# A change to a kernel

A Trainium2 kernel in Tile for eight cores. Each change is traced through the code before it is run; then its result is given, and at the end why.

## The inputs

From the reference program:

~~~python
D_MODEL = 2048
BATCH = 1
SEQ = 256
DEPTH = 2
CHUNK = 64
N_GROUPS = 4
W_G = D_MODEL // N_GROUPS
D_MIX = N_GROUPS * W_G
GMLP_BLOCK = 128
GMLP_HEADS = 4
GMLP_HEAD_DIM = W_G // GMLP_HEADS
MLA_NOPE = 128
MLA_ROPE = 64
MLA_V = 128
MLA_HEADS = W_G // MLA_V
Q_LORA = 3 * D_MODEL // 16
KV_LORA = D_MODEL // 8
ROPE_THETA = 10000.0
Q_BLOCK = 128
SCONV_K = 3
CONF_K = 31
D_FF = 11 * D_MODEL // 4
FFN_K = 3
LN_EPS = 1e-5
RMS_EPS = 1e-6
ALPHA = (2.0 * DEPTH) ** 0.25
BETA = (8.0 * DEPTH) ** -0.25
IN_WIDTHS = (2 * W_G, Q_LORA, KV_LORA, MLA_ROPE, W_G, W_G, W_G, 2 * W_G)
IN_COLS = sum(IN_WIDTHS)
IN_SPLITS = tuple(sum(IN_WIDTHS[:i + 1]) for i in range(len(IN_WIDTHS) - 1))
kernel_name = "hybrid_headgroup_streaming_encoder"
~~~

The reference program's inputs, by name, type and shape, before any split over the cores:

~~~text
x: bfloat16 [1, 256, 2048]
c: bfloat16 [1, 2048]
w_mod: bfloat16 [2, 2048, 12288]
b_mod: bfloat16 [2, 12288]
w_in: bfloat16 [2, 2048, 4288]
gmlp_ln_g: bfloat16 [2, 512]
gmlp_ln_b: bfloat16 [2, 512]
gmlp_w_s: bfloat16 [2, 4, 128, 128]
gmlp_b_s: bfloat16 [2, 4, 128]
mla_q_norm: bfloat16 [2, 384]
mla_w_uq: bfloat16 [2, 384, 768]
mla_kv_norm: bfloat16 [2, 256]
mla_w_ukv: bfloat16 [2, 256, 1024]
sconv_w: bfloat16 [2, 3, 512]
conf_w_dw: bfloat16 [2, 31, 512]
conf_b_dw: bfloat16 [2, 512]
conf_ln_g: bfloat16 [2, 512]
conf_ln_b: bfloat16 [2, 512]
w_out: bfloat16 [2, 2048, 2048]
post_mix_g: bfloat16 [2, 2048]
post_mix_b: bfloat16 [2, 2048]
ffn_w_up: bfloat16 [2, 2048, 11264]
ffn_w_conv: bfloat16 [2, 3, 5632]
ffn_b_conv: bfloat16 [2, 5632]
ffn_w_down: bfloat16 [2, 5632, 2048]
post_ffn_g: bfloat16 [2, 2048]
post_ffn_b: bfloat16 [2, 2048]
~~~

## The kernel

This version passes the check below. Parts that the changes do not touch are left out, as marked.

~~~python
import math
import numpy as np
import concourse.bass as bass
from concourse import mybir
BF = mybir.dt.bfloat16
FH = mybir.dt.float16
F32 = mybir.dt.float32
ALU = mybir.AluOpType
ACT = mybir.ActivationFunctionType
AX = mybir.AxisListType
ALL = ("core_a", "core_b", "hbm")
HEAD = ("core_a", "core_b")
GROUPS = [list(range(8))]
D = 2048
T = 128
NH = 2
DEPTH = 2
ALPHA = (2.0 * DEPTH) ** 0.25
GC = 0.7978845608028654
NEG = -1e30
def input_shard_spec():
    last8 = (None, ALL)
# ... lines 23 to 43 left out
def _tables():
# ... lines 45 to 50 left out
    cs = np.concatenate([cos, cos, -sin, sin], 0)
    rope = np.concatenate([c4, s4, cs], 1).astype(np.float32)
    perm = np.zeros((128, 8, 128), np.float32)
    for m in range(64):
        for dst, src in ((m, m), (64 + m, (m + 32) % 64)):
            perm[96 + src % 8, src // 8, dst] = 1.0
    ident = np.eye(128, dtype=np.float32)
    mask = np.zeros((128, 256), np.float32)
# ... lines 59 to 62 left out
    sel[64:96, 1] = 1.0 / 256
    sel[0:64, 2] = 1.0 / 512
    sel[0, 3] = 0.0
    sel[:, 4] = 1.0
    f32 = np.concatenate([rope, ident], 1)
    b16 = np.concatenate([ident, perm.reshape(128, 1024), mask, sel], 1)
    return f32, b16
class K:
    pass
def kernel(tc, ins, outs):
    nc = tc.nc
    out = outs[0]
    f32np, b16np = _tables()
    tabf_d = nc.inline_tensor(f32np, name="tabf")
    tabb_d = nc.inline_tensor(b16np, name="tabb")
    pid = nc.sync.partition_id()
    V, S, P, PE = nc.vector, nc.scalar, nc.gpsimd, nc.tensor
    import contextlib
    with contextlib.ExitStack() as es:
        cp = es.enter_context(tc.sbuf_pool(name="cp", bufs=1))
        wp = es.enter_context(tc.sbuf_pool(name="wp", bufs=1))
        ap_ = es.enter_context(tc.sbuf_pool(name="ap", bufs=2))
        psb = es.enter_context(tc.psum_pool(name="psb", bufs=4))
        pss = es.enter_context(tc.psum_pool(name="pss", bufs=4))
        def ct(shape, dt, name):
            return cp.tile(shape, dt, name=name)
        def at(shape, dt, tag, bufs=1):
            return ap_.tile(shape, dt, name=tag, tag=tag, bufs=bufs)
        def big(shape=(128, 512), dt=F32):
            return psb.tile(list(shape), dt, name="big", tag="big")
        def small(shape, dt=F32):
            return pss.tile(list(shape), dt, name="small", tag="small")
        S.preload_act_table_set("natural_log_exp_and_others")
        def collect(dst, src, pat, stream, kind="repeat"):
            with tc.collective(
                replica_groups=GROUPS, shared_outs=[dst], sems=1, stream=stream
            ) as cc:
                (rs,) = cc.sems
                inc = cc.remote_dma_broadcast_einops(dst, src, remote_sem=rs, **{kind: pat})
                cc.wait_inc(rs, inc, acquire=[dst])
        wloads = []
        def wdma(o, i):
            ins_ = nc.sync.dma_start(out=o, in_=i)
            if len(wloads) >= 3:
                tc.add_manual_dep(
                    ins_.ins,
                    wloads[-3].ins.name,
                    mybir.DependencyInfo(mybir.DependencyClass.Sync, mybir.DependencyReason.DATA),
                    reason="window",
                )
            wloads.append(ins_)
            return ins_
        cT = ct([128, 16], BF, "cT")
        nc.sync.dma_start(out=cT[:], in_=ins["c"][0].rearrange("(p k) -> p k", k=16))
        xin = ct([128, 2, 256], BF, "xin")
        nc.sync.dma_start(out=xin[:], in_=ins["x"][0].rearrange("(h p) d -> p h d", p=128))
        modw = {}
        def load_mod(l, m):
            v = ins["w_mod"][l].rearrange("(p k) c -> p k c", k=16)
            modw[l, m] = []
            for q in range(2):
                w = wp.tile([128, 8, 256], BF, name="wmod", tag="wmod", bufs=3)
                wdma(w[:], v[:, 8 * q : 8 * q + 8, bass.ds(pid * 256 + m * 2048, 256)])
                modw[l, m].append(w)
        tabb = ct([128, 128 + 1024 + 256 + 8], BF, "tabb")
        P.dma_start(out=tabb[:], in_=tabb_d[:, :])
        tabf = ct([128, 896], F32, "tabf")
        S.dma_start(out=tabf[:], in_=tabf_d[:, :])
        C4, S4, CS = tabf[:, 0:256], tabf[:, 256:512], tabf[:, 512:768]
        identf = tabf[:, 768:896]
        identb = tabb[:, 0:128]
        perm = tabb[:, 128:1152].rearrange("p (r m) -> p r m", r=8)
        mkq, mkk = tabb[:, 1152:1280], tabb[:, 1280:1408]
        selb = tabb[:, 1408:1416]
        load_mod(0, 0)
        load_mod(0, 1)
        vr = ct([20, 256], BF, "vr")
        spid = S.partition_id()
        for l in range(2):
            S.dma_start(
                out=vr[6 * l : 6 * l + 6, :],
                in_=ins["b_mod"][l].rearrange("(m c) -> m c", m=6)[:, bass.ds(spid * 256, 256)],
            )
        for i, nm in enumerate(["post_mix_g", "post_mix_b", "post_ffn_g", "post_ffn_b"]):
            S.dma_start(out=vr[12 + 2 * i : 14 + 2 * i, :], in_=ins[nm][:, :])
        cr = ct([72, 128], BF, "cr")
        V.memset(cr[:], 0.0)
        for l in range(2):
            S.dma_start(out=cr[31 * l : 31 * l + 31, 0:64], in_=ins["conf_w_dw"][l])
            S.dma_start(out=cr[31 * l + 28 : 31 * l + 31, 64:128], in_=ins["sconv_w"][l])
        for i, nm in enumerate(["gmlp_ln_g", "conf_b_dw", "conf_ln_g", "conf_ln_b"]):
            S.dma_start(out=cr[62 + 2 * i : 64 + 2 * i, 0:64], in_=ins[nm][:, :])
        fr = ct([8, 704], BF, "fr")
        for l in range(2):
            S.dma_start(out=fr[3 * l : 3 * l + 3, :], in_=ins["ffn_w_conv"][l])
        S.dma_start(out=fr[6:8, :], in_=ins["ffn_b_conv"][:, :])
        ws_in = ct([128, 2, 128], BF, "ws_in")
        for l in range(2):
            S.dma_start(out=ws_in[:, l, :], in_=ins["gmlp_w_s"][l, 0])
        bsr = ct([128, 2, 128], BF, "bsr")
        V.memset(bsr[:], 0.0)
        S.dma_start(out=bsr[0:1, :, :], in_=ins["gmlp_b_s"][:, 0, :].unsqueeze(0))
        gb_b = ct([128, 2, 64], BF, "gb_b")
        S.dma_start(out=gb_b[:], in_=ins["gmlp_ln_b"][:, :].unsqueeze(0).broadcast_to([128, 2, 64]))
        gn = ct([128, 2, 8], BF, "gn")
        V.memset(gn[:], 0.0)
        for l in range(2):
            S.dma_start(out=gn[0:48, l, :], in_=ins["mla_q_norm"][l].rearrange("(r p) -> p r", p=48))
            S.dma_start(out=gn[64:96, l, :], in_=ins["mla_kv_norm"][l].rearrange("(r p) -> p r", p=32))
        w_in_t, w_o_t, w_q_t, w_k_t = [], [], [], []
        def load_win(l):
            w = wp.tile([128, 16, 552], BF, name="win", tag="win", bufs=1)
            V.memset(w[:, :, 496:512], 0.0)
            v = ins["w_in"][l].rearrange("(k p) c -> p k c", p=128)
            segs = [
                (448, 1024, 48, 48), (512, 1408, 32, 32), (544, 1664, 8, 8),
                (0, 0, 64, 64), (64, 1728, 64, 64), (128, 3776, 64, 64), (192, 2240, 64, 64),
                (256, 3264, 64, 64), (320, 2752, 64, 64), (384, 512, 64, 64),
            ]
            for dst, base, mul, n in segs:
                wdma(w[:, :, dst : dst + n], v[:, :, bass.ds(pid * mul + base, n)])
            w_in_t.append(w)
        def load_mla(l):
            wq = wp.tile([128, 8, 384], FH, name="wq", tag="wq", bufs=1)
            wk = wp.tile([128, 8, 192], FH, name="wk", tag="wk", bufs=1)
            wr = wp.tile([128, 8, 192], BF, name="wr", tag="wr", bufs=1)
            V.memset(wq[:], 0.0)
            V.memset(wk[:], 0.0)
            v = ins["mla_w_uq"][l].rearrange("(r p) c -> p r c", p=48)
            wdma(wr[0:48], v)
            kv = ins["mla_w_ukv"][l].rearrange("(r p) c -> p r c", p=32)
            h = pid // 2
            wdma(wr[64:96, :, 0:128], kv[:, :, bass.ds(h * 256, 128)])
            wdma(wr[64:96, :, 128:192], kv[:, :, bass.ds(h * 128 + pid * 64 + 128, 64)])
            g = gn[0:48, l, :].unsqueeze(2).broadcast_to([48, 8, 192])
            V.tensor_tensor(wq[0:48, :, 0:192], wr[0:48], g, ALU.mult)
            gk = gn[64:96, l, :].unsqueeze(2).broadcast_to([32, 8, 192])
            V.tensor_tensor(wk[64:96, :, :], wr[64:96, :, :], gk, ALU.mult)
            V.tensor_copy(wq[0:48, :, 192:256], wq[0:48, :, 128:192])
            for o in (256, 320):
                V.tensor_copy(wq[0:48, :, o : o + 32], wq[0:48, :, 160:192])
                V.tensor_copy(wq[0:48, :, o + 32 : o + 64], wq[0:48, :, 128:160])
            w_q_t.append(wq)
            w_k_t.append(wk)
        def load_wout(l):
            w = wp.tile([128, 8, 2, 256], BF, name="wo", tag="wo", bufs=1)
            for j, half, grp in ((0, 0, 0), (0, 1, 2), (1, 0, 3), (1, 1, 1)):
                wdma(
                    w[64 * half : 64 * half + 64, :, j, :],
                    ins["w_out"][l, 512 * grp : 512 * grp + 512, :].rearrange("(r p) c -> p r c", p=64),
                )
            w_o_t.append(w)
        def load_up(l):
            v = ins["ffn_w_up"][l].rearrange("(k p) c -> p k c", p=128)
            ch = []
            for q in range(4):
                w = wp.tile([128, 4, 2, 704], BF, name="wup", tag="wup", bufs=4)
                for g in range(2):
                    wdma(w[:, :, g, :], v[:, 4 * q : 4 * q + 4, bass.ds(pid * 704 + g * 5632, 704)])
                ch.append(w)
            return ch
        def combine_up(ch):
            w = wp.tile([128, 16, 2, 64], BF, name="wcomb", tag="wcomb", bufs=1)
            for q in range(4):
                V.tensor_copy(w[:, 4 * q : 4 * q + 4, :, :], ch[q][:, :, :, 640:704])
            return w
        wd_last = ct([128, 2048], BF, "wdl")
        P.memset(wd_last[64:128, :], 0.0)
        def load_down(l):
            v = ins["ffn_w_down"][l]
            ch = []
            for q in range(5):
                w = wp.tile([128, 2048], BF, name="wdn", tag="wdn", bufs=5)
                wdma(w[:], v[128 * q : 128 * q + 128, :])
                ch.append(w)
            wdma(wd_last[0:64, :], v[640:704, :])
            ch.append(wd_last)
            return ch
        def transpose(dst_ps, src, kpart):
            PE.transpose(dst_ps, src, identb[0:kpart, 0:kpart])
        identh = ct([128, 128], FH, "identh")
        V.tensor_copy(identh[:], identb)
        eps_ln = ct([128, 1], F32, "eps_ln")
        V.memset(eps_ln[:], 1e-5)
        eps_rms = ct([128, 1], F32, "eps_rms")
        V.memset(eps_rms[:], 1e-6)
        ones_b = ct([128, 128], BF, "ones_b")
        V.memset(ones_b[:], 1.0)
        vcol = ct([128, 2, 20], F32, "vcol")
        pv = small([128, 2, 32], BF)
        for j in range(2):
            transpose(pv[:, j, 0:20], vr[:, 128 * j : 128 * j + 128], 20)
        V.tensor_copy(vcol[:], pv[:, :, 0:20])
        ccol = ct([128, 72], F32, "ccol")
        pc = small([128, 72], BF)
        transpose(pc[:], cr[0:72, :], 72)
        V.tensor_copy(ccol[:], pc[:])
        ccolb = ct([128, 64], BF, "ccolb")
        V.tensor_copy(ccolb[:], pc[:, 0:64])
        fcol = ct([128, 6, 8], F32, "fcol")
        V.memset(fcol[:], 0.0)
        pf = small([128, 6, 8], BF)
        for i in range(6):
            n = 128 if i < 5 else 64
            transpose(pf[0:n, i, :], fr[:, 128 * i : 128 * i + n], 8)
        V.tensor_copy(fcol[:, 0:5, :], pf[:, 0:5, :])
        V.tensor_copy(fcol[0:64, 5, :], pf[0:64, 5, :])
        ce = ct([128, 16], F32, "ce")
        S.activation(ce[:], cT[:], ACT.Exp, scale=-1.0)
        V.tensor_scalar(ce[:], ce[:], 1.0, None, ALU.add)
        V.reciprocal(ce[:], ce[:])
        V.tensor_tensor(ce[:], cT[:], ce[:], ALU.mult)
        cact = ct([128, 16, 2], BF, "cact")
        V.tensor_copy(cact[:, :, 0], ce[:])
        V.tensor_tensor(cact[:, :, 1], ce[:], cact[:, :, 0], ALU.subtract)
        wsT = ct([128, 2, 128], BF, "wsT")
        pw = small([128, 2, 128], BF)
        for l in range(2):
            transpose(pw[:, l, :], ws_in[:, l, :], 128)
        V.tensor_copy(wsT[:], pw[:])
        V.memset(wsT[64:128, :, 0:64], 0.0)
# ... lines 284 to 287 left out
        for l in range(2):
            pt = small([64, 128])
            PE.matmul(pt[:], gb_b[:, l, :], wsT[:, l, :], start=True, stop=False)
            PE.matmul(pt[:], one0[:], bsr[:, l, :], start=False, stop=True)
            V.tensor_copy(trow[0:64, l, :], pt[:])
        cd = []
        def build_taps(l):
            t_ = wp.tile([128, 31, 128], BF, name="cd", tag="cd", bufs=1)
            V.tensor_tensor(
                t_[:],
                identb.unsqueeze(1).broadcast_to([128, 31, 128]),
                ccolb[:, 31 * l : 31 * l + 31].unsqueeze(2).broadcast_to([128, 31, 128]),
                ALU.mult,
            )
            cd.append(t_)
        build_taps(0)
        wst = {}
        for n, (l, nm) in enumerate([(0, "mix"), (0, "ffn"), (1, "mix"), (1, "ffn")]):
            g = vcol[:, :, 12 + l if nm == "mix" else 16 + l]
            b = vcol[:, :, 14 + l if nm == "mix" else 18 + l]
            t_ = ct([128, 2, 8], BF, f"wst{n}")
            inv = 1.0 / D
            V.memset(t_[:, :, 0:1], inv)
            V.tensor_scalar(t_[:, :, 1], g, inv, None, ALU.mult)
            V.scalar_tensor_tensor(t_[:, :, 2], g, inv, g, ALU.mult, ALU.mult)
            V.scalar_tensor_tensor(t_[:, :, 3], g, inv, b, ALU.mult, ALU.mult)
            V.tensor_scalar(t_[:, :, 4], b, inv, None, ALU.mult)
            V.scalar_tensor_tensor(t_[:, :, 5], b, inv, b, ALU.mult, ALU.mult)
            wst[l, nm] = t_
        xh = [ct([128, 30 + 256], FH, f"xh{l}") for l in range(2)]
        gbuf = [ct([128, 6, 2 + 256], FH, "gb")] * 2
        kT = [ct([128, 256], FH, f"kT{l}") for l in range(2)]
        krT = [ct([128, 256], FH, f"krT{l}") for l in range(2)]
        vT = [ct([128, 2, 128], FH, f"vT{l}") for l in range(2)]
# ... lines 322 to 324 left out
        P.memset(gbuf[0][:, :, 0:2], 0.0)
        vn = [ct([128, 128], FH, f"vn{h}") for h in range(2)]
        hid = [ct([128, 6, T], BF, f"hid{h}") for h in range(2)]
        for h in range(2):
# ... lines 329 to 331 left out
        def mod_part(l, ms):
            pm = small([128, len(ms), 2, 2])
            for a, m in enumerate(ms):
                w = modw[l, m]
                for j in range(2):
                    for k in range(16):
                        PE.matmul(
                            pm[:, a, j, :], w[k // 8][:, k % 8, 128 * j : 128 * j + 128], cact[:, k, :],
                            start=(k == 0), stop=(k == 15),
                        )
            for a, m in enumerate(ms):
                t_ = ct([128, 2], F32, f"mod{l}_{m}")
                bias = vcol[:, :, 6 * l + m]
                V.scalar_tensor_tensor(t_[:], pm[:, a, :, 0], 1.0 if m in (1, 2, 4, 5) else 0.0, bias, ALU.add, ALU.add)
                V.tensor_tensor(t_[:], t_[:], pm[:, a, :, 1], ALU.add)
                mod[l, m] = t_
        def rstd(dst, negvar, eps):
            n = dst.shape[1]
            lnv = at([128, n], F32, "lnv", 4)
            S.activation(lnv[:], negvar, ACT.Ln, scale=-1.0, bias=eps)
            S.activation(dst, lnv[:], ACT.Exp, scale=-0.5)
        def bcast_rows(ps, cols):
            for i, c in enumerate(cols):
                PE.matmul(ps[:, i, :], c.broadcast_to([128, 128]), identf, start=True, stop=True)
        hall = [ct([128, 16, T], FH, f"hall{h}") for h in range(2)]
        yall = [ct([128, 16, T], FH, f"yall{h}") for h in range(2)]
        rsum = [yall[h][:].rearrange("p (r j) t -> p r (j t)", j=2) for h in range(2)]
# ... lines 359 to 362 left out
        def norm(h, z, post, pre):
# ... lines 364 to 416 left out
            if post:
# ... lines 418 to 424 left out
                for j in range(2):
                    V.tensor_scalar(x1[:, j, :], n[:, j, :], post[0][:, j : j + 1], post[1][:, j : j + 1], ALU.mult, ALU.add)
            if not pre:
                return x1
            pb2 = small([128, 2, 128])
            bcast_rows(pb2, list(pre_c))
            bc = lambda p, i: p[:, i : i + 1, :].broadcast_to([128, 2, T])
            m = at([128, 2, T], F32, "m")
            V.tensor_tensor(m[:], x1[:], bc(pb2, 0), ALU.mult)
            V.tensor_tensor(m[:], m[:], bc(pb2, 1), ALU.add)
            hm = at([128, 2, T], FH, f"hm{h}")
            for j in range(2):
                V.tensor_scalar(hm[:, j, :], m[:, j, :], pre[0][:, j : j + 1], pre[1][:, j : j + 1], ALU.mult, ALU.add)
            collect(hall[h][:].rearrange("p (r j) t -> p r (j t)", j=2), hm[:].rearrange("p j t -> p (j t)"), "R p f -> S p R f", f"h{h}")
            a = at([128, 2, T], F32, f"ax{h}")
            S.mul(a[:], x1[:], ALPHA)
            ax[h] = a
            return x1
        def sigm(dst, e):
            V.tensor_scalar(dst, e, 1.0, None, ALU.add)
            V.reciprocal(dst, dst)
        def gelu(src, n, tag, h):
            a = at([128, n], F32, f"ga{tag}{h}")
            b = at([128, n], F32, f"gb{tag}{h}")
            p = src.shape[0]
            A, B = a[0:p, :], b[0:p, :]
            S.activation(A, src, ACT.Square)
            V.tensor_scalar(A, A, 2 * GC * 0.044715, 2 * GC, ALU.mult, ALU.add)
            V.tensor_tensor(A, A, src, ALU.mult)
            S.activation(A, A, ACT.Exp, scale=-1.0)
            sigm(A, A)
            V.tensor_tensor(B, src, A, ALU.mult)
            return B
        def mixers(l, h):
            t0 = T * h
            H, W = hall[h], w_in_t[l]
            def proj(dst, lo, n):
                for k in range(16):
                    PE.matmul(dst, W[:, k, lo : lo + n], H[:, k, :], start=(k == 0), stop=(k == 15))
            pl = big([104, T])
            proj(pl[:], 448, 104)
            lm = at([128, T], FH, f"lm{h}")
            S.copy(lm[0:104, :], pl[:])
            collect(lall[h][0:104], lm[0:104, :], "R p f -> S p R f", f"l{h}")
            m2 = big([128, T])
            proj(m2[:], 128, 128)
            m3 = big([128, T])
            proj(m3[:], 256, 128)
            pvv = small([128, 64])
            for k in range(16):
                PE.matmul(pvv[:], H[:, k, :], W[:, k, 384:448], start=(k == 0), stop=(k == 15))
            m1 = big([128, T])
            proj(m1[:], 0, 128)
            sg = at([128, T], F32, "sg")
            S.activation(sg[0:64, :], m2[0:64, :], ACT.Exp, scale=-1.0)
            S.copy(sg[64:128, :], m2[64:128, :])
            sigm(sg[0:64, :], sg[0:64, :])
            V.tensor_tensor(xh[l][:, 30 + t0 : 30 + t0 + T], sg[:], m3[:], ALU.mult)
            gv = gelu(pvv[:], 64, "v", h)
            cs = at([128, 4], F32, f"cs{h}")
            jk = at([128, 64], F32, "jk")
            S.activation(jk[:], gv, ACT.Copy, scale=1.0 / 512, accum_out=cs[:, 0:1])
            S.activation(jk[:], gv, ACT.Square, scale=512.0**-0.5, accum_out=cs[:, 1:2])
            pcv = small([128, T])
            for k in range(31):
                PE.matmul(pcv[:], cd[l][:, k, :], xh[l][:, t0 + k : t0 + k + T], start=(k == 0), stop=(k == 30))
            Y = at([128, 2, T], FH, f"Y{h}")
            sb = at([128, T], F32, "sb")
            S.copy(sb[64:128, :], m1[64:128, :])
            yd = at([128, T], FH, f"yd{h}")
            S.activation(yd[:], pcv[:], ACT.Identity, bias=ccol[:, 64 + l : 65 + l])
            yq = at([128, T], BF, "yq")
            S.activation(yq[:], yd[:], ACT.Square)
# ... lines 498 to 504 left out
            LA = lall[h]
# ... lines 506 to 519 left out
            wq, wk = w_q_t[l], w_k_t[l]
            def lat(dst, w, lo, n=128):
                for R in range(8):
                    PE.matmul(dst, w[0:104, R, lo : lo + n], LA[0:104, R, :], start=(R == 0), stop=(R == 7))
# ... lines 524 to 572 left out
            V.tensor_tensor(nv[:, 0:2], s2[:, :, 0], s2[:, :, 0], ALU.mult)
            V.tensor_tensor(nv[:, 2:4], nv[:, 0:2], s2[:, :, 1], ALU.subtract)
            rstd(nv[:, 4:6], nv[:, 2:4], eps_ln[:])
            V.scalar_tensor_tensor(nv[:, 6:8], s2[:, :, 0], -1.0, nv[:, 4:6], ALU.mult, ALU.mult)
            V.tensor_scalar(vn[h][:, 0:64], gv, nv[:, 4:5], nv[:, 6:7], ALU.mult, ALU.add)
            pcb = small([128, 2, 128])
            bcast_rows(pcb, [nv[:, 5:6], nv[:, 7:8]])
            pmx = small([128, T])
            PE.matmul(pmx[:], vn[h][:], wsT[:, l, :], start=True, stop=True)
            ya = at([128, T], F32, "ya")
            V.scalar_tensor_tensor(ya[0:64, :], pmx[0:64, :], ccol[0:64, 62 + l : 63 + l], trow[0:64, l, :], ALU.mult, ALU.add)
            V.tensor_tensor(Y[0:64, 0, :], ya[0:64, :], gu, ALU.mult)
            yn = at([128, T], F32, "yn")
            N = yn[0:64, :]
            V.tensor_tensor(N, yd[0:64, :], pcb[0:64, 0, :], ALU.mult)
            V.tensor_tensor(N, N, pcb[0:64, 1, :], ALU.add)
            V.tensor_scalar(N, N, ccol[0:64, 66 + l : 67 + l], ccol[0:64, 68 + l : 69 + l], ALU.mult, ALU.add)
            ye = at([128, T], F32, "ye")
            S.activation(ye[0:64, :], N, ACT.Exp, scale=-1.0)
            sigm(ye[0:64, :], ye[0:64, :])
            V.tensor_tensor(Y[0:64, 1, :], N, ye[0:64, :], ALU.mult)
            collect(yall[h][:].rearrange("p (r j) t -> p r (j t)", j=2), Y[:].rearrange("p j t -> p (j t)"), "R p f -> S p R f", f"h{h}")
        def resid(h, ps, gate):
            z = at([128, 2, T], F32, f"z{h}")
            for j in range(2):
                V.scalar_tensor_tensor(z[:, j, :], ps[:, j, :], gate[:, j : j + 1], ax[h][:, j, :], ALU.mult, ALU.add)
            return z
        def out_proj(l, h):
            W = w_o_t[l]
            ps = big([128, 2, T])
            for j in range(2):
                for k in range(16):
                    PE.matmul(ps[:, j, :], W[:, k // 2, k % 2, 128 * j : 128 * j + 128], yall[h][:, k, :], start=(k == 0), stop=(k == 15))
            return resid(h, ps, mod[l, 2])
        def ffn_up(l, h, W, WC):
            H = hall[h]
            t0 = T * h
            for i in (5, 0, 1, 2, 3, 4):
                if i == 5:
                    pg = big([128, T])
                    for k in range(16):
                        PE.matmul(pg[:], WC[:, k, :, :].rearrange("p g c -> p (g c)"), H[:, k, :], start=(k == 0), stop=(k == 15))
                    n = 64
                    gp, vp = pg[0:64, :], pg[64:128, :]
                else:
                    n = 128
                    pg = big([128, T])
                    for k in range(16):
                        PE.matmul(pg[:], W[k // 4][:, k % 4, 0, 128 * i : 128 * i + 128], H[:, k, :], start=(k == 0), stop=(k == 15))
                    pv_ = big([128, T])
                    for k in range(16):
                        PE.matmul(pv_[:], W[k // 4][:, k % 4, 1, 128 * i : 128 * i + 128], H[:, k, :], start=(k == 0), stop=(k == 15))
                    gp, vp = pg[:], pv_[:]
                G = gbuf[l]
                fc = lambda c: fcol[0:n, i, c : c + 1]
                S.copy(G[0:n, i, 2 + t0 : 2 + t0 + T], gp)
                a = at([128, T], F32, "fa", 2)[0:n, :]
                S.activation(a, gp, ACT.Identity, scale=fc(3 * l + 2), bias=fc(6 + l))
                V.scalar_tensor_tensor(a, G[0:n, i, 1 + t0 : 1 + t0 + T], fc(3 * l + 1), a, ALU.mult, ALU.add)
                V.scalar_tensor_tensor(a, G[0:n, i, t0 : t0 + T], fc(3 * l), a, ALU.mult, ALU.add)
                e = at([128, T], F32, "fe", 2)[0:n, :]
                S.activation(e, a, ACT.Exp, scale=-1.0)
                sigm(e, e)
                V.tensor_tensor(a, a, vp, ALU.mult)
                V.tensor_tensor(hid[h][0:n, i, :], a, e, ALU.mult)
        def ffn_down(l, h, W):
            dm = at([128, 8, 2, T], FH, "dm")
            for b in range(4):
                ps = big([128, 4, T])
                for m in range(4):
                    c0 = 128 * (4 * b + m)
                    for n_, i in enumerate((5, 0, 1, 2, 3, 4)):
                        PE.matmul(ps[:, m, :], W[i][:, c0 : c0 + 128], hid[h][:, i, :], start=(n_ == 0), stop=(n_ == 5))
                dst = dm[:, 2 * b : 2 * b + 2, :, :].rearrange("p s j t -> p (s j) t")
                if b % 2:
                    S.copy(dst, ps[:])
                else:
                    V.tensor_copy(dst, ps[:])
            collect(rsum[h], dm[:].rearrange("p s j t -> p s (j t)"), "R p S f -> S p R f", f"h{h}", "rearrange")
            pz = big([128, 2, T])
            for R in range(8):
                PE.matmul(pz[:].rearrange("p j t -> p (j t)"), identh[:], rsum[h][:, R, :], start=(R == 0), stop=(R == 7))
            return resid(h, pz, mod[l, 5])
        def final(h, x1):
            xb = at([128, 2, T], BF, f"xb{h}")
            V.tensor_copy(xb[:], x1[:])
            po = small([128, 2, 128], BF)
            for j in range(2):
                transpose(po[:, j, :], xb[:, j, :], 128)
            fm = at([128, 256], BF, f"fm{h}")
            V.tensor_copy(fm[:], po[:].rearrange("p j d -> p (j d)"))
            fo = yall[h][:].rearrange("p (r j) t -> p r (j t)", j=2).bitcast(BF)
            collect(fo, fm[:], "R p f -> S p R f", f"h{h}")
            nc.sync.dma_start(out=out[0, T * h : T * h + T, :], in_=yall[h][:].rearrange("p k t -> p (k t)").bitcast(BF))
        load_win(0)
        load_mla(0)
        load_mod(0, 2)
        load_wout(0)
        load_mod(0, 3)
        load_mod(0, 4)
        wup = load_up(0)
        load_mod(0, 5)
        wdn = load_down(0)
        z0 = []
        for h in range(2):
            px = small([128, 2, T], BF)
            for j in range(2):
                transpose(px[:, j, :], xin[:, h, 128 * j : 128 * j + 128], 128)
            z = at([128, 2, T], F32, f"z{h}")
            V.tensor_copy(z[:], px[:])
            z0.append(z)
        mod_part(0, (0, 1))
        for h in range(2):
            norm(h, z0[h], None, (mod[0, 1], mod[0, 0]))
        for l in range(2):
            nxt = None
            for h in range(2):
                mixers(l, h)
            mod_part(l, (2,))
            mod_part(l, (3, 4))
            pg, pb = vcol[:, :, 12 + l], vcol[:, :, 14 + l]
            for h in range(2):
                z = out_proj(l, h)
                norm(h, z, (pg, pb, wst[l, "mix"]), (mod[l, 4], mod[l, 3]))
            mod_part(l, (5,))
            if l == 0:
                load_mod(1, 0)
                load_mod(1, 1)
                load_win(1)
                load_mla(1)
                build_taps(1)
            wcomb = combine_up(wup)
            for h in range(2):
                ffn_up(l, h, wup, wcomb)
            if l == 0:
                mod_part(1, (0, 1))
                load_mod(1, 2)
                load_wout(1)
                load_mod(1, 3)
                load_mod(1, 4)
                nup = load_up(1)
            pg, pb = vcol[:, :, 16 + l], vcol[:, :, 18 + l]
            for h in range(2):
                z = ffn_down(l, h, wdn)
                if l == 0:
                    norm(h, z, (pg, pb, wst[l, "ffn"]), (mod[1, 1], mod[1, 0]))
                else:
                    x1 = norm(h, z, (pg, pb, wst[l, "ffn"]), None)
                    final(h, x1)
            if l == 0:
                load_mod(1, 5)
                wdn = load_down(1)
                wup = nup
~~~

## The check

Each version is built for the chip and then run in the instruction-level simulator with its race detector on. The run must end, and the outputs must be finite and agree with the reference within bounds. A version can fail by a data race, a semaphore race, a deadlock, NaN or inf, wrong values, a read of memory that it has not written, or a refusal by the build. The simulator fills memory that was never written with NaN and refuses most reads of bytes that still belong to an earlier tile. Tile gives a tile its slot at its first write; tiles of one tag take their slots in the order in which the code first writes them, while other ready work may be reordered; a deadlock over slots is found when the kernel is built.

## Change 1, to the kernel above

~~~diff
--- before.py
+++ after.py
@@ -1,4 +1,5 @@
 import math
+import ml_dtypes
 import numpy as np
 import concourse.bass as bass
 from concourse import mybir
@@ -66,7 +67,7 @@
     sel[:, 4] = 1.0
     f32 = np.concatenate([rope, ident], 1)
     b16 = np.concatenate([ident, perm.reshape(128, 1024), mask, sel], 1)
-    return f32, b16
+    return f32, b16.astype(ml_dtypes.bfloat16)
 class K:
     pass
 def kernel(tc, ins, outs):
@@ -119,15 +120,15 @@
         modw = {}
         def load_mod(l, m):
             v = ins["w_mod"][l].rearrange("(p k) c -> p k c", k=16)
-            modw[l, m] = []
+            w = wp.tile([128, 16, 256], BF, name="wup", tag="wup", bufs=5)
             for q in range(2):
-                w = wp.tile([128, 8, 256], BF, name="wmod", tag="wmod", bufs=3)
-                wdma(w[:], v[:, 8 * q : 8 * q + 8, bass.ds(pid * 256 + m * 2048, 256)])
-                modw[l, m].append(w)
+                wdma(w[:, 8 * q : 8 * q + 8, :], v[:, 8 * q : 8 * q + 8, bass.ds(pid * 256 + m * 2048, 256)])
+            modw[l, m] = w
         tabb = ct([128, 128 + 1024 + 256 + 8], BF, "tabb")
-        P.dma_start(out=tabb[:], in_=tabb_d[:, :])
+        S.dma_start(out=tabb[:, 0:128], in_=tabb_d[:, 0:128])
         tabf = ct([128, 896], F32, "tabf")
-        S.dma_start(out=tabf[:], in_=tabf_d[:, :])
+        S.dma_start(out=tabf[:, 768:896], in_=tabf_d[:, 768:896])
+        P.dma_start(out=tabb[:, 128:1416], in_=tabb_d[:, 128:1416])
         C4, S4, CS = tabf[:, 0:256], tabf[:, 256:512], tabf[:, 512:768]
         identf = tabf[:, 768:896]
         identb = tabb[:, 0:128]
@@ -146,33 +147,45 @@
         for i, nm in enumerate(["post_mix_g", "post_mix_b", "post_ffn_g", "post_ffn_b"]):
             S.dma_start(out=vr[12 + 2 * i : 14 + 2 * i, :], in_=ins[nm][:, :])
         cr = ct([72, 128], BF, "cr")
-        V.memset(cr[:], 0.0)
-        for l in range(2):
-            S.dma_start(out=cr[31 * l : 31 * l + 31, 0:64], in_=ins["conf_w_dw"][l])
-            S.dma_start(out=cr[31 * l + 28 : 31 * l + 31, 64:128], in_=ins["sconv_w"][l])
+        P.memset(cr[:], 0.0)
+        for l in range(2):
+            P.dma_start(out=cr[31 * l : 31 * l + 31, 0:64], in_=ins["conf_w_dw"][l])
+            P.dma_start(out=cr[31 * l + 28 : 31 * l + 31, 64:128], in_=ins["sconv_w"][l])
         for i, nm in enumerate(["gmlp_ln_g", "conf_b_dw", "conf_ln_g", "conf_ln_b"]):
-            S.dma_start(out=cr[62 + 2 * i : 64 + 2 * i, 0:64], in_=ins[nm][:, :])
+            P.dma_start(out=cr[62 + 2 * i : 64 + 2 * i, 0:64], in_=ins[nm][:, :])
         fr = ct([8, 704], BF, "fr")
         for l in range(2):
-            S.dma_start(out=fr[3 * l : 3 * l + 3, :], in_=ins["ffn_w_conv"][l])
-        S.dma_start(out=fr[6:8, :], in_=ins["ffn_b_conv"][:, :])
+            P.dma_start(out=fr[3 * l : 3 * l + 3, :], in_=ins["ffn_w_conv"][l])
+        P.dma_start(out=fr[6:8, :], in_=ins["ffn_b_conv"][:, :])
         ws_in = ct([128, 2, 128], BF, "ws_in")
         for l in range(2):
-            S.dma_start(out=ws_in[:, l, :], in_=ins["gmlp_w_s"][l, 0])
+            P.dma_start(out=ws_in[:, l, :], in_=ins["gmlp_w_s"][l, 0])
         bsr = ct([128, 2, 128], BF, "bsr")
-        V.memset(bsr[:], 0.0)
-        S.dma_start(out=bsr[0:1, :, :], in_=ins["gmlp_b_s"][:, 0, :].unsqueeze(0))
+        P.memset(bsr[:], 0.0)
+        P.dma_start(out=bsr[0:1, :, :], in_=ins["gmlp_b_s"][:, 0, :].unsqueeze(0))
         gb_b = ct([128, 2, 64], BF, "gb_b")
-        S.dma_start(out=gb_b[:], in_=ins["gmlp_ln_b"][:, :].unsqueeze(0).broadcast_to([128, 2, 64]))
+        P.dma_start(out=gb_b[:], in_=ins["gmlp_ln_b"][:, :].unsqueeze(0).broadcast_to([128, 2, 64]))
         gn = ct([128, 2, 8], BF, "gn")
-        V.memset(gn[:], 0.0)
-        for l in range(2):
-            S.dma_start(out=gn[0:48, l, :], in_=ins["mla_q_norm"][l].rearrange("(r p) -> p r", p=48))
-            S.dma_start(out=gn[64:96, l, :], in_=ins["mla_kv_norm"][l].rearrange("(r p) -> p r", p=32))
+        P.memset(gn[:], 0.0)
+        for l in range(2):
+            P.dma_start(out=gn[0:48, l, :], in_=ins["mla_q_norm"][l].rearrange("(r p) -> p r", p=48))
+            P.dma_start(out=gn[64:96, l, :], in_=ins["mla_kv_norm"][l].rearrange("(r p) -> p r", p=32))
+        gnf = ct([128, 2, 8], F32, "gnf")
+        P.tensor_copy(gnf[:], gn[:])
+        P.dma_start(out=tabf[:, 0:768], in_=tabf_d[:, 0:768])
         w_in_t, w_o_t, w_q_t, w_k_t = [], [], [], []
+        win_ = ct([128, 16, 552], BF, "win")
+        P.memset(win_[:, :, 496:512], 0.0)
+        wq_ = ct([128, 8, 384], FH, "wq")
+        wk_ = ct([128, 8, 192], FH, "wk")
+        wr_ = ct([128, 8, 192], BF, "wr")
+        cd_ = ct([128, 31, 128], BF, "cd")
+        P.memset(wk_[0:64], 0.0)
+        P.memset(wk_[96:128], 0.0)
+        for R in range(0, 8, 2):
+            P.memset(wq_[:, R : R + 2, :], 0.0)
         def load_win(l):
-            w = wp.tile([128, 16, 552], BF, name="win", tag="win", bufs=1)
-            V.memset(w[:, :, 496:512], 0.0)
+            w = win_
             v = ins["w_in"][l].rearrange("(k p) c -> p k c", p=128)
             segs = [
                 (448, 1024, 48, 48), (512, 1408, 32, 32), (544, 1664, 8, 8),
@@ -183,21 +196,16 @@
                 wdma(w[:, :, dst : dst + n], v[:, :, bass.ds(pid * mul + base, n)])
             w_in_t.append(w)
         def load_mla(l):
-            wq = wp.tile([128, 8, 384], FH, name="wq", tag="wq", bufs=1)
-            wk = wp.tile([128, 8, 192], FH, name="wk", tag="wk", bufs=1)
-            wr = wp.tile([128, 8, 192], BF, name="wr", tag="wr", bufs=1)
-            V.memset(wq[:], 0.0)
-            V.memset(wk[:], 0.0)
+            wq, wk, wr = wq_, wk_, wr_
             v = ins["mla_w_uq"][l].rearrange("(r p) c -> p r c", p=48)
             wdma(wr[0:48], v)
             kv = ins["mla_w_ukv"][l].rearrange("(r p) c -> p r c", p=32)
             h = pid // 2
             wdma(wr[64:96, :, 0:128], kv[:, :, bass.ds(h * 256, 128)])
             wdma(wr[64:96, :, 128:192], kv[:, :, bass.ds(h * 128 + pid * 64 + 128, 64)])
-            g = gn[0:48, l, :].unsqueeze(2).broadcast_to([48, 8, 192])
-            V.tensor_tensor(wq[0:48, :, 0:192], wr[0:48], g, ALU.mult)
-            gk = gn[64:96, l, :].unsqueeze(2).broadcast_to([32, 8, 192])
-            V.tensor_tensor(wk[64:96, :, :], wr[64:96, :, :], gk, ALU.mult)
+            for R in range(8):
+                S.activation(wq[0:48, R, 0:192], wr[0:48, R, :], ACT.Copy, scale=gnf[0:48, l, R : R + 1])
+                S.activation(wk[64:96, R, :], wr[64:96, R, :], ACT.Copy, scale=gnf[64:96, l, R : R + 1])
             V.tensor_copy(wq[0:48, :, 192:256], wq[0:48, :, 128:192])
             for o in (256, 320):
                 V.tensor_copy(wq[0:48, :, o : o + 32], wq[0:48, :, 160:192])
@@ -216,7 +224,7 @@
             v = ins["ffn_w_up"][l].rearrange("(k p) c -> p k c", p=128)
             ch = []
             for q in range(4):
-                w = wp.tile([128, 4, 2, 704], BF, name="wup", tag="wup", bufs=4)
+                w = wp.tile([128, 4, 2, 704], BF, name="wup", tag="wup", bufs=5)
                 for g in range(2):
                     wdma(w[:, :, g, :], v[:, 4 * q : 4 * q + 4, bass.ds(pid * 704 + g * 5632, 704)])
                 ch.append(w)
@@ -248,6 +256,19 @@
         V.memset(eps_rms[:], 1e-6)
         ones_b = ct([128, 128], BF, "ones_b")
         V.memset(ones_b[:], 1.0)
+        one_f = ct([128, 1], F32, "one_f")
+        V.memset(one_f[:], 1.0)
+        def sigm(t):
+            S.activation(t, t, ACT.Exp, scale=-1.0)
+            S.activation(t, t, ACT.Ln, bias=one_f[0 : t.shape[0], :])
+            S.activation(t, t, ACT.Exp, scale=-1.0)
+        ce = ct([128, 16], F32, "ce")
+        V.tensor_scalar(ce[:], cT[:], -40.0, None, ALU.max)
+        sigm(ce[:])
+        V.tensor_tensor(ce[:], cT[:], ce[:], ALU.mult)
+        cact = ct([128, 16, 2], BF, "cact")
+        V.tensor_copy(cact[:, :, 0], ce[:])
+        V.tensor_tensor(cact[:, :, 1], ce[:], cact[:, :, 0], ALU.subtract)
         vcol = ct([128, 2, 20], F32, "vcol")
         pv = small([128, 2, 32], BF)
         for j in range(2):
@@ -257,8 +278,6 @@
         pc = small([128, 72], BF)
         transpose(pc[:], cr[0:72, :], 72)
         V.tensor_copy(ccol[:], pc[:])
-        ccolb = ct([128, 64], BF, "ccolb")
-        V.tensor_copy(ccolb[:], pc[:, 0:64])
         fcol = ct([128, 6, 8], F32, "fcol")
         V.memset(fcol[:], 0.0)
         pf = small([128, 6, 8], BF)
@@ -267,14 +286,6 @@
             transpose(pf[0:n, i, :], fr[:, 128 * i : 128 * i + n], 8)
         V.tensor_copy(fcol[:, 0:5, :], pf[:, 0:5, :])
         V.tensor_copy(fcol[0:64, 5, :], pf[0:64, 5, :])
-        ce = ct([128, 16], F32, "ce")
-        S.activation(ce[:], cT[:], ACT.Exp, scale=-1.0)
-        V.tensor_scalar(ce[:], ce[:], 1.0, None, ALU.add)
-        V.reciprocal(ce[:], ce[:])
-        V.tensor_tensor(ce[:], cT[:], ce[:], ALU.mult)
-        cact = ct([128, 16, 2], BF, "cact")
-        V.tensor_copy(cact[:, :, 0], ce[:])
-        V.tensor_tensor(cact[:, :, 1], ce[:], cact[:, :, 0], ALU.subtract)
         wsT = ct([128, 2, 128], BF, "wsT")
         pw = small([128, 2, 128], BF)
         for l in range(2):
@@ -292,14 +303,9 @@
             V.tensor_copy(trow[0:64, l, :], pt[:])
         cd = []
         def build_taps(l):
-            t_ = wp.tile([128, 31, 128], BF, name="cd", tag="cd", bufs=1)
-            V.tensor_tensor(
-                t_[:],
-                identb.unsqueeze(1).broadcast_to([128, 31, 128]),
-                ccolb[:, 31 * l : 31 * l + 31].unsqueeze(2).broadcast_to([128, 31, 128]),
-                ALU.mult,
-            )
-            cd.append(t_)
+            for k in range(31):
+                S.activation(cd_[:, k, :], identb, ACT.Copy, scale=ccol[:, 31 * l + k : 31 * l + k + 1])
+            cd.append(cd_)
         build_taps(0)
         wst = {}
         for n, (l, nm) in enumerate([(0, "mix"), (0, "ffn"), (1, "mix"), (1, "ffn")]):
@@ -336,7 +342,7 @@
                 for j in range(2):
                     for k in range(16):
                         PE.matmul(
-                            pm[:, a, j, :], w[k // 8][:, k % 8, 128 * j : 128 * j + 128], cact[:, k, :],
+                            pm[:, a, j, :], w[:, k, 128 * j : 128 * j + 128], cact[:, k, :],
                             start=(k == 0), stop=(k == 15),
                         )
             for a, m in enumerate(ms):
@@ -440,9 +446,6 @@
             S.mul(a[:], x1[:], ALPHA)
             ax[h] = a
             return x1
-        def sigm(dst, e):
-            V.tensor_scalar(dst, e, 1.0, None, ALU.add)
-            V.reciprocal(dst, dst)
         def gelu(src, n, tag, h):
             a = at([128, n], F32, f"ga{tag}{h}")
             b = at([128, n], F32, f"gb{tag}{h}")
@@ -451,8 +454,8 @@
             S.activation(A, src, ACT.Square)
             V.tensor_scalar(A, A, 2 * GC * 0.044715, 2 * GC, ALU.mult, ALU.add)
             V.tensor_tensor(A, A, src, ALU.mult)
-            S.activation(A, A, ACT.Exp, scale=-1.0)
-            sigm(A, A)
+            V.tensor_scalar(A, A, -40.0, None, ALU.max)
+            sigm(A)
             V.tensor_tensor(B, src, A, ALU.mult)
             return B
         def mixers(l, h):
@@ -476,9 +479,9 @@
             m1 = big([128, T])
             proj(m1[:], 0, 128)
             sg = at([128, T], F32, "sg")
-            S.activation(sg[0:64, :], m2[0:64, :], ACT.Exp, scale=-1.0)
+            V.tensor_scalar(sg[0:64, :], m2[0:64, :], -40.0, None, ALU.max)
             S.copy(sg[64:128, :], m2[64:128, :])
-            sigm(sg[0:64, :], sg[0:64, :])
+            sigm(sg[0:64, :])
             V.tensor_tensor(xh[l][:, 30 + t0 : 30 + t0 + T], sg[:], m3[:], ALU.mult)
             gv = gelu(pvv[:], 64, "v", h)
             cs = at([128, 4], F32, f"cs{h}")
@@ -588,8 +591,8 @@
             V.tensor_tensor(N, N, pcb[0:64, 1, :], ALU.add)
             V.tensor_scalar(N, N, ccol[0:64, 66 + l : 67 + l], ccol[0:64, 68 + l : 69 + l], ALU.mult, ALU.add)
             ye = at([128, T], F32, "ye")
-            S.activation(ye[0:64, :], N, ACT.Exp, scale=-1.0)
-            sigm(ye[0:64, :], ye[0:64, :])
+            V.tensor_scalar(ye[0:64, :], N, -40.0, None, ALU.max)
+            sigm(ye[0:64, :])
             V.tensor_tensor(Y[0:64, 1, :], N, ye[0:64, :], ALU.mult)
             collect(yall[h][:].rearrange("p (r j) t -> p r (j t)", j=2), Y[:].rearrange("p j t -> p (j t)"), "R p f -> S p R f", f"h{h}")
         def resid(h, ps, gate):
@@ -631,8 +634,8 @@
                 V.scalar_tensor_tensor(a, G[0:n, i, 1 + t0 : 1 + t0 + T], fc(3 * l + 1), a, ALU.mult, ALU.add)
                 V.scalar_tensor_tensor(a, G[0:n, i, t0 : t0 + T], fc(3 * l), a, ALU.mult, ALU.add)
                 e = at([128, T], F32, "fe", 2)[0:n, :]
-                S.activation(e, a, ACT.Exp, scale=-1.0)
-                sigm(e, e)
+                V.tensor_scalar(e, a, -40.0, None, ALU.max)
+                sigm(e)
                 V.tensor_tensor(a, a, vp, ALU.mult)
                 V.tensor_tensor(hid[h][0:n, i, :], a, e, ALU.mult)
         def ffn_down(l, h, W):
@@ -664,14 +667,15 @@
             fo = yall[h][:].rearrange("p (r j) t -> p r (j t)", j=2).bitcast(BF)
             collect(fo, fm[:], "R p f -> S p R f", f"h{h}")
             nc.sync.dma_start(out=out[0, T * h : T * h + T, :], in_=yall[h][:].rearrange("p k t -> p (k t)").bitcast(BF))
-        load_win(0)
-        load_mla(0)
-        load_mod(0, 2)
-        load_wout(0)
-        load_mod(0, 3)
-        load_mod(0, 4)
-        wup = load_up(0)
-        load_mod(0, 5)
+        def load_layer(l):
+            load_win(l)
+            load_mla(l)
+            load_mod(l, 2)
+            load_wout(l)
+            for m in (3, 4, 5):
+                load_mod(l, m)
+            return load_up(l)
+        wup = load_layer(0)
         wdn = load_down(0)
         z0 = []
         for h in range(2):
@@ -681,36 +685,30 @@
             z = at([128, 2, T], F32, f"z{h}")
             V.tensor_copy(z[:], px[:])
             z0.append(z)
-        mod_part(0, (0, 1))
+        mod_part(0, (0,))
+        mod_part(0, (1,))
         for h in range(2):
             norm(h, z0[h], None, (mod[0, 1], mod[0, 0]))
         for l in range(2):
-            nxt = None
-            for h in range(2):
-                mixers(l, h)
+            mixers(l, 0)
             mod_part(l, (2,))
-            mod_part(l, (3, 4))
+            mixers(l, 1)
+            for m in (3, 4, 5):
+                mod_part(l, (m,))
             pg, pb = vcol[:, :, 12 + l], vcol[:, :, 14 + l]
             for h in range(2):
                 z = out_proj(l, h)
                 norm(h, z, (pg, pb, wst[l, "mix"]), (mod[l, 4], mod[l, 3]))
-            mod_part(l, (5,))
-            if l == 0:
-                load_mod(1, 0)
-                load_mod(1, 1)
-                load_win(1)
-                load_mla(1)
-                build_taps(1)
             wcomb = combine_up(wup)
             for h in range(2):
                 ffn_up(l, h, wup, wcomb)
             if l == 0:
-                mod_part(1, (0, 1))
-                load_mod(1, 2)
-                load_wout(1)
-                load_mod(1, 3)
-                load_mod(1, 4)
-                nup = load_up(1)
+                load_mod(1, 0)
+                load_mod(1, 1)
+                mod_part(1, (0,))
+                mod_part(1, (1,))
+                wup = load_layer(1)
+                build_taps(1)
             pg, pb = vcol[:, :, 16 + l], vcol[:, :, 18 + l]
             for h in range(2):
                 z = ffn_down(l, h, wdn)
@@ -720,6 +718,4 @@
                     x1 = norm(h, z, (pg, pb, wst[l, "ffn"]), None)
                     final(h, x1)
             if l == 0:
-                load_mod(1, 5)
                 wdn = load_down(1)
-                wup = nup
~~~

### Trace

1. The diff, in order.
- `b16` becomes a bfloat16 inline tensor.
- `load_mod`: two half tiles of tag "wmod" (3 slots) become one [128,16,256] tile of tag "wup", bufs=5.
- `tabb` and `tabf` arrive in column pieces on the S and P queues.
- `cr`, `fr`, `ws_in`, `bsr`, `gb_b`, `gn`: memsets and DMAs move to P. `gnf` is new.
- `win_`, `wq_`, `wk_`, `wr_`, `cd_` become single constant tiles, memset once.
- `load_mla` and `build_taps` scale on S, per R or per tap.
- `sigm` becomes Exp, Ln, Exp in place with bias `one_f`, behind a clamp at -40. The `ce` block moves earlier.
- `ccolb` goes. `load_layer` collects the loads, and the `mod_part` calls are reordered.

2. Bfloat16 table. The destination `tabb` is BF, so the new S transfer casts nothing; the Trainium skill's DMA page confines casts to GpSimd, and no cast remains here. Column pieces 0:128 and 128:1416 cover 1416; `tabf` pieces 768:896 and 0:768 cover 896. Every later slice has a writer.

3. Space. A mod tile is 16·256·2 = 8192 B and an up chunk is 4·2·704·2 = 11264 B, so the tag takes 5·11264 = 56320 B. Before, it was 4·11264 + 3·4096 = 57344 B. `gnf` adds 64 B and `one_f` a few; `ccolb` gave up 128 B. The moved tiles had one buffer each already. The total shrinks.

4. Could the five "wup" slots close a cycle in layer 0? First writes in order: mod0..mod4 take s0..s4. mod5 needs s0, released by `mod_part(0, (0,))`, whose inputs are mod0 and `cact`. up0 needs s1, released by `mod_part(0, (1,))`. up1 needs mod2 released: `mod_part(0, (2,))` after `mixers(0, 0)`. That mixer reads `win_`, `wq_`, `wk_`, all loaded ahead of mod2. up2 and up3 need mod3 and mod4, read after `mixers(0, 1)`, again with nothing behind them in the load chain. mod5 is loaded before up0, so `mod_part(0, (5,))` does not wait on an up chunk. The window edge to `wloads[-3]` only points backwards, and `load_down(0)` behind it is needed first at `ffn_down`. No cycle.

5. Layer 1, same question. After `ffn_up(0)`, mod(1,0) takes mod5's slot and mod(1,1) takes up0's; both loads are written after the last read of the old chunks. mod(1,2), (1,3), (1,4) take the slots of up1, up2, up3. mod(1,5) takes that of mod(1,0), freed by `mod_part(1, (0,))`, written before `load_layer(1)`. The new up0 takes that of mod(1,1). The new up1 waits for `mod_part(1, (2,))`, after `mixers(1, 0)`; up2 and up3 wait for parts 3 and 4.
Does anything those mixers need stand behind up1? They need win, mla, taps and `ffn_down(0)` with the old `wdn`; win and mla precede mod2 in the window chain, and taps depend on `ccol`. `load_down(1)` follows up3 but is used only by `ffn_down(1)`. The blocked loads sit on the sync queue and come in text order before the `ffn_down(0)` collectives; a blocked load is not ready work, and ready work may be placed ahead of it. Closed.

6. PSUM tags. `pm` now falls between the two mixers. Its first write needs only mod(l,2), so a later "small" tile is not held by anything behind it. In `pm` the j groups run one after another: the second start clears bits over the bank, not data, as the Trainium skill's PSUM page states, and group j=0 is complete by then.

7. Persistent tiles. `win_[:, :, 496:512]` is zeroed once; the segments write 448:496, 512:544, 544:552 and 0:448, so the zeros survive layer 1 and all 552 columns have a writer. `wq_` is zeroed over R pairs 0,2,4,6, all 8 rows; later writes touch rows 0:48 only and cover 0:192, 192:256, 256:288, 288:320, 320:352, 352:384. `wk_` is zeroed on 0:64 and 96:128, while 64:96 is written in all eight R by S. `lat` reads 0:104, so nothing unwritten is reached.
Can layer 1's rewrite hit layer 0's readers? `load_layer(1)` follows both layer-0 mixers in text, and Tile tracks write-after-read on the same tile across engines. `build_taps(1)` likewise follows both `pcv` loops.

8. Scaling on S. `wr_[0:48, R, :]` is 192 wide against `wq_[0:48, R, 0:192]`; scale is `gnf[0:48, l, R:R+1]`, a [48,1] F32 operand on the same partitions. For wk, all operands sit on 64:96. `gnf` is copied after the `gn` DMAs. The taps use `ccol[:, 31*l+k]`, columns 0..61 in F32, holding the bf16 values that `ccolb` held. The ScalarE page allows a pointer scale.

9. Moved P memsets then DMAs on `cr`, `bsr`, `gn`: the same tile, so Tile orders them. All are SBUF, so GpSimd is legal; `gn`'s cast copy reads SBUF too.

10. `sigm`. At the clamp, exp(40) = 2.35e17, ln(1+that) = 40, exp(-40) = 4e-18: finite. At large x, e = 0, ln 1 = 0, exp 0 = 1. Does the in-place chain keep its input where a product needs it? `ce` multiplies by `cT`; gelu by `src`; the ffn keeps `a` apart from `e`; `ye` leaves N alone. `one_f[0:t.shape[0], :]` starts at partition 0, as do `sg[0:64]`, `ye[0:64]`, `e`, `A`. `one_f` is memset before its first use in `ce`. The three functions are in the preloaded exp-and-ln set.

11. Names. `sigm` is now defined above `gelu` and `mixers`; the old definition is gone. Parts of `mixers` are left out, and no verdict is drawn from them. `wup` is reassigned after `ffn_up(0)`, and `combine_up` in layer 1 takes the new list; `ffn_down(0)` still holds the old `wdn`. `modw[l, m]` is one tile, and `w[:, k, ...]` indexes 0..15 in range.

12. Weighing. The riskiest change is the shared five-slot tag; the rotation in steps 4 and 5 is closed by mod5 loading before up0 and by `mod_part(1, (0,))` standing before `load_layer(1)`. Remaining doubt lies in the builder's taking a bfloat16 inline array and in the unseen lines. The forecast is a pass.

Verdict before the run: it passes the check (chance of passing: 80 in 100).

### Result

The version passed the check.

## Why change 1 passed

A near version deadlocked:

~~~text
concourse.bass_interp.DeadlockException: Deadlock detected!
Tile wup_2181 (needed by I-2182, InstDMACopy from kernel.py::106) is waiting for a slot of tag 'wup' (without tag= or offset=, a tile's tag is its name) of pool 'wp' (bufs=5); all of that tag's slots are held by wup_2161, wup_2169, wup_2172, wup_2175, wup_2178.
If the tiles on a line above must be live at the same time, raise bufs= for their tag or give some of them another tag.
Core 0, ins I-2183, InstDMACopy from kernel.py::106 deadlocked waiting for instruction I-2182, InstDMACopy from kernel.py::106 to start in instruction I-2183
[cut]
~~~

From that version to this one:

~~~diff
--- before.py
+++ after.py
@@ -182,4 +182,5 @@
         cd_ = ct([128, 31, 128], BF, "cd")
         P.memset(wk_[0:64], 0.0)
+        P.memset(wk_[96:128], 0.0)
         for R in range(0, 8, 2):
             P.memset(wq_[:, R : R + 2, :], 0.0)
@@ -674,6 +675,7 @@
             for m in (3, 4, 5):
                 load_mod(l, m)
-            return load_up(l), load_down(l)
-        wup, wdn = load_layer(0)
+            return load_up(l)
+        wup = load_layer(0)
+        wdn = load_down(0)
         z0 = []
         for h in range(2):
@@ -706,12 +708,9 @@
                 mod_part(1, (0,))
                 mod_part(1, (1,))
-                wdn0 = wdn
-                wup, wdn = load_layer(1)
+                wup = load_layer(1)
                 build_taps(1)
-            else:
-                wdn0 = wdn
             pg, pb = vcol[:, :, 16 + l], vcol[:, :, 18 + l]
             for h in range(2):
-                z = ffn_down(l, h, wdn0)
+                z = ffn_down(l, h, wdn)
                 if l == 0:
                     norm(h, z, (pg, pb, wst[l, "ffn"]), (mod[1, 1], mod[1, 0]))
@@ -719,2 +718,4 @@
                     x1 = norm(h, z, (pg, pb, wst[l, "ffn"]), None)
                     final(h, x1)
+            if l == 0:
+                wdn = load_down(1)
~~~

The place most easily broken is the order of `load_down(1)` against `ffn_down(0)`. `wd_last` is one tile made by `ct`, rewritten by `wdma(wd_last[0:64, :], ...)` in every `load_down` and read through `W[5]`. In this version `wdn = load_down(1)` stands after the loop that calls `ffn_down(0, ...)`, so the rewrite waits for layer 0's reads, and nothing layer 0 needs waits on it.

In the near version `load_layer(1)` also ran `load_down(1)`, before `ffn_down` with `wdn0`. Keeping the old list did not keep the old `wd_last`: its later write precedes the read in program order, so `ffn_down(0)` had to wait for layer 1's load.

That load is chained by `wloads[-3]` behind earlier loads. Counting ids, the holders wup_2161, 2169, 2172, 2175 and 2178 are likely mod(1,2), (1,3), (1,4), (1,5) and up0, and wup_2181 is up1. up1 needs `mod_part(1, (2,))`, whose `pm` reads nothing from the mixers but takes its turn in the "small" tag after the tiles of `mixers(1, 0)`, which need `ffn_down(0)`: a cycle. The five `wdn` slots likely close another. The printed part of the message names only the `wup` tag; the `wd_last` link is read from the code. In the passing version up1 waits likewise, but `ffn_down(0)` does not depend on it.

On a chip. No chip run of this version is shown, and a pass in the simulator leaves that open.

The trace in hindsight. The forecast was right. Step 5 decided it: its slot rotation recounts correctly (up1 takes mod(1,2)'s slot), and it asks whether `ffn_down(0)` stands behind up1. No step that carries the verdict is false, but three sentences are. Step 1 says that all five constant tiles are memset, while `wr_` and `cd_` are not. Step 6 says that the first write of `pm` needs only mod(l,2), while it also needs `cact` and its turn in the "small" tag behind the tiles of `mixers(l, 0)`. Step 10 counts three functions where `sigm` uses two, Exp and Ln.

The closing there is incomplete. "`load_down(1)` follows up3 but is used only by `ffn_down(1)`" never considers that it rewrites the shared `wd_last`, and that its place after the loop is what keeps `ffn_down(0)` free; step 11 likewise checks only that the old `wdn` is held. The remark in step 5 on the blocked loads and the `ffn_down(0)` collectives rested on a guess about placement.

The pass settles, for the build and simulator, the bfloat16 inline table and the five-slot rotation.

To carry over. When weight loads are moved ahead of the previous layer's compute, check every single-buffer tile they rewrite, here `wd_last`: an old reader written later must then wait for the new load, and any slot or window chain behind that load can close a cycle.
